# A change to a kernel

A Trainium2 kernel in raw Bass. Each change is traced through the code before it is run; then its result is given, and at the end why.

## The inputs

From the reference program:

~~~python
D_MODEL = 1024
BATCH = 1
SEQ = 512
DEPTH = 1
CHUNK = 64
D_MIX = D_MODEL
LRU_WIDTH = D_MIX // 4
LRU_HEADS = 4
LRU_HEAD_DIM = LRU_WIDTH // LRU_HEADS
CONV_WIDTH = 4
LRU_C = 8.0
FOX_WIDTH = D_MIX // 2
FOX_HEAD_DIM = 64
FOX_HEADS = FOX_WIDTH // FOX_HEAD_DIM
Q_BLOCK = 128
RWKV_WIDTH = D_MIX - LRU_WIDTH - FOX_WIDTH
RWKV_HEAD_DIM = 64
RWKV_HEADS = RWKV_WIDTH // RWKV_HEAD_DIM
DECAY_RANK = 32
AAA_RANK = 32
GATE_RANK = 64
N_GROUPS = 4
EXPERTS_PER_GROUP = 4
N_EXPERTS = N_GROUPS * EXPERTS_PER_GROUP
TOP_K = 2
D_EXPERT = 256
NORM_EPS = 1e-6
GN_EPS = 64e-5
LRU_COLS = 2 * LRU_WIDTH
FOX_COLS = 3 * FOX_WIDTH + FOX_HEADS
RWKV_COLS = 3 * RWKV_WIDTH + DECAY_RANK + AAA_RANK + GATE_RANK
D_IN = LRU_COLS + FOX_COLS + RWKV_COLS
DEPTH_2 = 2
CHUNK_2 = 128
RET_HEADS = 4
RET_QK_DIM = 128
RET_V_DIM = 256
RET_QK_WIDTH = RET_HEADS * RET_QK_DIM
RET_V_WIDTH = RET_HEADS * RET_V_DIM
GMLP_GROUPS = 4
GMLP_WIDTH = D_MODEL
GMLP_GROUP_DIM = GMLP_WIDTH // GMLP_GROUPS
def setup_inputs(seed=0):
    out = dict(first_inputs(seed))
    for name, value in second_inputs(seed + 1).items():
        if name != "x":
            out[name + "_2"] = value
    return out
def setup_inputs(seed=0):
    import zlib
    import numpy as np
    out = dict(_drawn_inputs(seed))
    spreads = {}
    factors = {'lru_ba': 8.0,
     'lru_bx': 8.0,
     'lru_norm_g': 3.165,
     'fox_qnorm_g': 3.039,
     'fox_knorm_g': 4.147,
     'fox_norm_g': 3.015,
     'rwkv_w2': 8.0,
     'rwkv_a0': 3.407,
     'rwkv_kk': 4.609,
     'rwkv_ka': 3.477,
     'rwkv_ln_g': 5.893,
     'rwkv_ln_b': 8.0,
     'norm2_g': 3.059,
     'router_gb': 3.899,
     'router_eb': 5.293,
     'b_ada_2': 3.19,
     'norm1_2': 8.0,
     'norm2_2': 6.185,
     'bs_gmlp_2': 4.513,
     'vnorm_gmlp_2': 28.388,
     'b_pool_2': 51.645,
     'pool_scale_2': 3.768,
     'final_norm_2': 7.975}
    for name, (base, spread) in spreads.items():
        noise = np.random.default_rng([zlib.crc32(name.encode()), seed]).standard_normal(out[name].shape)
        drawn = base * np.exp(spread * noise) if base else spread * noise
        out[name] = __import__('jax').numpy.asarray(drawn.astype(out[name].dtype))
    for name, factor in factors.items():
        out[name] = (out[name] * factor).astype(out[name].dtype)
    return out
~~~

## The kernel

This version passes the check below. Parts that the changes do not touch are left out, as marked.

~~~python
from contextlib import ExitStack, contextmanager
import concourse.bass as bass
import numpy as np
from concourse import mybir
F32 = mybir.dt.float32
F32R = mybir.dt.float32r
I32 = mybir.dt.int32
ALU = mybir.AluOpType
ACT = mybir.ActivationFunctionType
AX = mybir.AxisListType
P = 128
TOK = 512
# ... lines 13 to 22 left out
STAIRS = TB + GROUPS - 1
# ... lines 24 to 29 left out
L_Q, L_K, L_V, L_G = 0, 1, 2, 4
L_VS, L_BR0, L_U, L_P, L_BR1 = 6, 8, 12, 14, 16
L_POOL, L_Y2 = 20, 22
# ... lines 33 to 41 left out
CH = 64
# ... lines 43 to 54 left out
V1, V1_COLS = _places([
# ... lines 56 to 59 left out
    ("inv_count", 64), ("ranks", 4), ("blk_end", 3), ("blk_no", 3), ("step", STAIRS), ("step4", STAIRS),
# ... lines 61 to 77 left out
class Steps:
# ... lines 79 to 83 left out
    def __call__(self, ins, sem=None, value=None):
        if sem is None:
# ... lines 86 to 92 left out
    def loop(self, count, steps):
        base = self.n + self.own
        with self.eng.Fori(0, count) as i:
# ... lines 96 to 99 left out
def build(nc, t):
    with ExitStack() as whole:
# ... lines 102 to 109 left out
        h_hi = sb("h_hi", [P, KT, TOK], F32R)
        h_lo = sb("h_lo", [P, KT, TOK], F32R)
# ... lines 112 to 124 left out
        slab_done = [sem(f"slab_done{j}") for j in range(2)]
        slab_out = [sem(f"slab_out{j}") for j in range(2)]
# ... lines 127 to 137 left out
        norm_val, norm_hi, h_ready = sem("norm_val"), sem("norm_hi"), sem("h_ready")
        ahead_hi, ahead_lo, ahead_out = sem("ahead_hi"), sem("ahead_lo"), sem("ahead_out")
# ... lines 140 to 144 left out
        def v1(name, i=0, rows=slice(0, P)):
            return vec[rows, V1[name].start + i:V1[name].start + i + 1]
        def inner(eng, count, first=0):
            eng.sem_inc(loops_begun, 1)
            return eng.Fori(first, count)
        def split(act, m, j):
            act.wait_ge(raw_loaded[j], 16 * m + 16)
            if not isinstance(m, int) or m > 0:
                act.wait_ge(slab_done[j], m)
            act.copy(w_hi[j][:], raw[j][:]).then_inc(w_hi_ready[j], 1)
        def split_next(act, m, j):
            split(act, m + j, 1 - j)
        def remainder(pool, m, j):
            pool.wait_ge(w_hi_ready[j], m + 1)
            pool.tensor_tensor(w_lo[j][:], raw[j][:], w_hi[j][:].bitcast(F32),
                               ALU.subtract).then_inc(w_lo_ready[j], 1)
        FRONT = (slice(0, SLAB // 2), slice(SLAB // 2, SLAB))
        def split_front(act, m, e):
            act.wait_ge(raw_loaded[0], 16 * m + 16)
            act.copy(w_hi[0][:, FRONT[0]], raw[0][:, FRONT[0]]).then_inc(front_hi, 1)
            act.copy(w_hi[0][:, FRONT[1]], raw[0][:, FRONT[1]]).then_inc(w_hi_ready[0], 1)
        def remainder_front(pool, m, e):
            for u, ready, done in ((0, (front_hi, e), front_lo), (1, (w_hi_ready[0], m + 1), w_lo_ready[0])):
# ... lines 168 to 176 stand in the diff
                slab_piece(pe, 0, k, hi, lo)
        def slab_starts(pe, m, j):
            pe.wait_ge(w_lo_ready[j], m + 1)
            if not isinstance(m, int) or m > 0:
                pe.wait_ge(slab_out[j], m)
        def slab_rows(pe, m, j, hi, lo, ready=None):
            slab_starts(pe, m, j)
            for k in range(KT):
                if ready is not None:
                    pe.wait_ge(ready[0], ready[1] + k + 1)
                slab_piece(pe, j, k, hi, lo)
        def slab_piece(pe, j, k, hi, lo, at=None):
            for f in range(2):
                cols = slice(k * SLAB_COLS + f * P, k * SLAB_COLS + f * P + P)
                out = pd[(2 * j if at is None else at) + f][:]
                pe.matmul(out, w_hi[j][:, cols], hi[:, k], start=(k == 0), stop=False)
                pe.matmul(out, w_hi[j][:, cols], lo[:, k], start=False, stop=False)
                last = pe.matmul(out, w_lo[j][:, cols], hi[:, k], start=False, stop=(k == KT - 1))
            if k == KT - 1:
                last.then_inc(slab_done[j], 1)
        def pair_tokens(pe, m, hi, lo, between=None):
            slab_starts(pe, m, 0)
            for b in range(TB):
                if b == 2:
                    pe.wait_ge(slab_out[1], m)
                token_piece(pe, 0, b, hi, lo)
            if between is not None:
                between()
            pe.wait_ge(w_lo_ready[1], m + 1)
            for b in range(TB):
                token_piece(pe, 1, b, hi, lo)
        def token_piece(pe, j, b, hi, lo):
            toks = slice(b * P, (b + 1) * P)
            for n in range(KT // 2):
                k, cols = KT // 2 * j + n, slice(n * TOK, (n + 1) * TOK)
                pe.matmul(pd[b][:], hi[:, k, toks], w_hi[j][:, cols], start=(k == 0), stop=False)
                pe.matmul(pd[b][:], lo[:, k, toks], w_hi[j][:, cols], start=False, stop=False)
                last = pe.matmul(pd[b][:], hi[:, k, toks], w_lo[j][:, cols], start=False, stop=(k == KT - 1))
            if b == TB - 1:
                last.then_inc(slab_done[j], 1)
            elif j == 1 and b == 1:
                last.then_inc(token_half, 1)
        def norm_squares(act, sq, parts):
            for n in parts:
                act.activation(sq[:, 2 * n:2 * n + 2], xT[:, 2 * n:2 * n + 2], ACT.Square).then_inc(norm_sq, 1)
        def norm_scalar(act, u, sq, shift=None, first=0):
            norm_squares(act, sq, range(first, 4))
            norm_roots(act, u)
            norm_hi_part(act, u, sq, shift)
        def norm_roots(act, u):
# ... lines 227 to 234 stand in the diff
                if shift is None:
                    ins = act.copy(h_hi[:, k], sq[:, k])
# ... lines 237 to 242 stand in the diff
            for b in range(TB):
                last = pe.matmul(px[0][:, b:b + 1], tile[:, b * P:(b + 1) * P], ones[:, 0:1],
                                 start=(first and b == 0), stop=final, skip_group_check=True)
            return last
        def spread_inverse(pe, u):
            pe.wait_ge(norm_inv, spread_count(u))
            for b in range(TB):
                last = pe.matmul(px[3][:, b * P:(b + 1) * P], T[:, 1, b:b + 1].to_broadcast([P, P]), ident[:],
                                 start=True, stop=True)
            last.then_inc(norm_spread, 1)
        def norm_tensor(pe, u, sq):
            for n in range(4):
                pe.wait_ge(norm_sq, 4 * u + n + 1)
                for k in range(2 * n, 2 * n + 2):
                    last = token_sums(pe, sq[:, k], k == 0, k == KT - 1)
            last.then_inc(norm_sum, 1)
        def norm_add(dve, u, sq, added, which=(1, 2)):
            for n in which:
                dve.wait_ge(norm_sq, 4 * u + n + 1)
                dve.tensor_tensor(sq[:, 0:2], sq[:, 0:2], sq[:, 2 * n:2 * n + 2], ALU.add).then_inc(norm_added, 1)
                dve.wait_ge(norm_added, added - 2 + n)
        def slabs_to_x(pe, m, hi, lo, ready, u, sq, added, raised=None):
            for n in range(3):
                slab_rows(pe, m + n // 2, n % 2, hi, lo, ready if n == 0 else None)
            slab_starts(pe, m + 1, 1)
            for f in range(2):
                for k in range(KT):
                    cols = slice(k * SLAB_COLS + f * P, k * SLAB_COLS + f * P + P)
                    out = pd[2 + f][:]
                    pe.matmul(out, w_hi[1][:, cols], hi[:, k], start=(k == 0), stop=False)
                    pe.matmul(out, w_hi[1][:, cols], lo[:, k], start=False, stop=False)
                    last = pe.matmul(out, w_lo[1][:, cols], hi[:, k], start=False, stop=(k == KT - 1))
                    if raised is None and f == 1 and k == 6:
# ... lines 276 to 278 left out
                last.then_inc(slab_done[1] if f else half_done, 1)
            if raised is None:
# ... lines 281 to 283 left out
            for k in range(KT):
# ... lines 285 to 291 left out
                elif k == 3:
                    spread_inverse(pe, u)
                elif k == 4:
# ... lines 295 to 301 left out
        def shift_products(pe, e):
            pe.wait_ge(shift_ready, e + 1)
            for k in range(KT):
                for part in (w_hi[0], w_lo[0]):
                    last = pe.matmul(px[1][0:2, 0:SLAB_COLS], shift_parts[:, k],
                                     part[:, k * SLAB_COLS:(k + 1) * SLAB_COLS],
                                     start=(k == 0 and part is w_hi[0]), stop=(k == KT - 1 and part is w_lo[0]))
# ... lines 309 to 318 left out
        def raise_vector(dve, e, tiles, hi, lo, gain):
            for k in tiles:
                dve.wait_ge(ahead_hi, 8 * e + k + 1)
                dve.scalar_tensor_tensor(lo[:, k], xT[:, k], gain(k), hi[:, k].bitcast(F32), ALU.mult,
# ... lines 323 to 332 left out
        def ahead_product(dve, v, m, e):
            v(dve.tensor_copy(T[:, 2], px[3][:]))
            dve.wait_ge(shift_turned, e + 1)
            dve.tensor_copy(shift_out[:, 0:2], px[1][:, 0:2])
            dve.wait_ge(slab_done[0], m + 1)
            for f in range(2):
                dve.tensor_tensor(T[:, f], pd[f][:], T[:, 2], ALU.mult).then_inc(ahead_out, 1)
        def add_raise(dve, v, at, gate, u, sq, added, hi, lo, gain):
            e = u - 2
            for n in range(3):
                add_to_x(dve, v, at + n // 2, n % 2, 4 * (n // 2), gate)
                raise_vector(dve, e, (2 * n, 2 * n + 1), hi, lo, gain)
# ... lines 345 to 349 left out
            raise_vector(dve, e, (6, 7), hi, lo, gain)
# ... lines 351 to 384 left out
            act.wait_ge(slab_out[1], m + 2)
            act.activation(sq[:, 7], xT[:, 7], ACT.Square).then_inc(norm_sq, 1)
            raise_scalar(act, (7,), raised, gain)
            split(act, m + 2, 1)
            norm_roots(act, u)
        def by_half(buffer, f):
            return buffer[:].rearrange("p (k f n) -> p k f n", k=KT, f=2)[:, :, f]
        def remainder_halves(pool, m, e):
            for f, ready in ((0, (half_split, e + 1)), (1, (w_hi_ready[1], m + 1))):
                pool.wait_ge(*ready)
                ins = pool.tensor_tensor(by_half(w_lo[1], f), by_half(raw[1], f), by_half(w_hi[1], f).bitcast(F32),
                                         ALU.subtract)
            ins.then_inc(w_lo_ready[1], 1)
        def spread_root(dve, u):
            dve.wait_ge(norm_root, u + 1)
            dve.reciprocal(T[:, 1, 0:TB], T[:, 0, 0:TB]).then_inc(norm_inv, 1)
            dve.wait_ge(norm_spread, spread_count(u))
        def norm_vector(dve, v, u, sq, gain, shift=None, m=None):
            if m is not None and u == 2:
                shift_keep(dve, 0)
            spread_root(dve, u)
            norm_scaled(dve, u, sq, gain, shift, v, m)
        def norm_scaled(dve, u, sq, gain, shift=None, v=None, m=None):
# ... lines 408 to 414 stand in the diff
                                             ALU.mult).then_inc(norm_val, 1)
                if step == 0:
                    continue
                k = step - 1
                dve.wait_ge(norm_hi, 8 * u + k + 1)
                if shift is None:
                    ins = dve.tensor_tensor(h_lo[:, k], sq[:, k], h_hi[:, k].bitcast(F32), ALU.subtract)
                else:
# ... lines 423 to 428 stand in the diff
        def ada_dot(dve, slot, rounds, tiles, row, into):
            dve.wait_ge(ada_loaded[slot], 16 * rounds + 16)
            dve.tensor_tensor_reduce(tiles[slot], tiles[slot], row, 1.0, 0.0, ALU.mult, ALU.add,
                                     into).then_inc(ada_used, 1)
        Y = sb("Y", [P, KT, TOK])
        stage = ExitStack()
        M = sb("M", [P, 36, TOK], ctx=stage)
        fl = sb("fl", [P, TOK], ctx=stage)
        c1 = sb("c1", [P, C1_COLS], ctx=stage)
        blk = sb("blk", [P, P], ctx=stage)
        small = sb("small", [P, 88], ctx=stage)
        A = M[:, 0:8]
        B_dec, B_a, kk = M[:, 8:10], M[:, 10:12], M[:, 12:14]
        cum = M[:, 14:16]
        G = M[:, 4:12].rearrange("p a (t n) -> p (a t) n", t=2)
        g_out, bonus = M[:, 20:22], M[:, 22:24]
        QR = M[:, 24:28].rearrange("p (a b) n -> p a b n", a=2)
        b_s, k_s = M[:, 28:30], M[:, 30:32]
        CT, YS = b_s, k_s
        v_tok = M[:, 32:34].rearrange("p a (b c) -> p (a b) c", b=2)
        k_tok = M[:, 34:36].rearrange("p a (b c) -> p (a b) c", b=2)
        b_tok = M[:, 2:4].rearrange("p a (b c) -> p (a b) c", b=2)
        OT = M[:, 28:30]
# ... lines 452 to 582 left out
        def _(pool):
            pool.memset(fl[:], 0.0).then_inc(fl_in, 1)
            remainder(pool, 1, 0)
            with pool.Fori(3, IN1_PAIRS) as m:
                for j in range(2):
                    remainder(pool, m, j)
            pool.wait_ge(slab_done[1], IN1_PAIRS)
# ... lines 590 to 596 left out
            remainder(pool, IN1_PAIRS, 0)
        @block.tensor
        def _(pe):
# ... lines 600 to 603 left out
            slab_rows(pe, 0, 0, h_hi, h_lo, (h_ready, 0))
            def pieces(m, j, first, count):
                if first == 0:
                    slab_starts(pe, m, j)
                for k in range(first, first + count):
                    slab_piece(pe, j, k, h_hi, h_lo)
# ... lines 610 to 613 left out
            for n, (rows, done) in enumerate(((slice(0, 32), lora_w), (slice(32, 64), lora_a))):
                for j in range(2):
                    last = pe.matmul(px[2 * n + j][:], lora[rows, j * P:(j + 1) * P], T[rows, 3],
# ... lines 617 to 653 left out
            token_piece(pe, 0, 0, h_hi, h_lo)
# ... lines 655 to 657 left out
            token_piece(pe, 0, 1, h_hi, h_lo)
            pe.wait_ge(tr_out, 6)
            for b in range(TB):
# ... lines 661 to 665 left out
                for j in range(2):
                    for at, src in ((0, b_s), (2 * CH, k_s)):
                        for w, u, rows, toks in places:
                            pe.matmul(px[w][chunk_rows(u), j * 256 + at:j * 256 + at + 2 * CH], src[rows, j, toks],
                                      QR[rows, j, :, toks], start=True, stop=True)
                    for w, u, rows, toks in places:
                        last = pe.matmul(px[2 + w][chunk_rows(u), j * CH:(j + 1) * CH], QR[rows, j, 0, toks],
                                         b_s[rows, j, toks], start=True, stop=True)
# ... lines 674 to 678 left out
                token_piece(pe, b // 2, (b + 2) % 4, h_hi, h_lo)
            for b in range(2, TB):
                token_piece(pe, 1, b, h_hi, h_lo)
# ... lines 682 to 712 left out
            def late_pieces(first, count):
                for p in range(first, first + count):
# ... lines 715 to 719 left out
                    slab_piece(pe, j, k, h_hi, h_lo, at=2 if p < 24 else 0)
# ... lines 721 to 741 left out
            def chunk_w(c):
                b, u = c // 2, c % 2
                rows, toks = slice(u * CH, (u + 1) * CH), slice(c * CH, (c + 1) * CH)
                pe.wait_ge(seq_s_out, c + 1)
                for j in range(2):
                    pe.matmul(seq_wu[rows, j * P:(j + 1) * P], QR[:, j, 0, toks], S_bd[c % 2][:, j * P:(j + 1) * P],
                              start=(j == 0), stop=False, skip_group_check=True)
                for h in range(HEADS):
                    last = pe.matmul(seq_wu[rows, h * CH:(h + 1) * CH], G[rows, item(h, b), 2 * CH:3 * CH],
                                     v_tok[rows, b, h * CH:(h + 1) * CH], start=False, stop=(h == HEADS - 1),
# ... lines 752 to 755 left out
            def chunk_known(c):
                b, u = c // 2, c % 2
                rows = slice(u * CH, (u + 1) * CH)
                if c:
                    pe.wait_ge(seq_o_out, c)
                for j in range(2):
                    pe.matmul(seq_so[:, j * P:(j + 1) * P], k_tok[rows, b, j * P:(j + 1) * P],
                              v_tok[rows, b, j * P:(j + 1) * P], start=(j == 0), stop=False,
                              skip_group_check=True)
            def chunk_o(c):
                b, u = c // 2, c % 2
                rows, toks = slice(u * CH, (u + 1) * CH), slice(c * CH, (c + 1) * CH)
# ... lines 768 to 771 left out
                for h in range(HEADS):
                    pe.matmul(seq_so[64 * (h % 2):64 * (h % 2) + 64, out_cols(h)],
                              v_tok[rows, b, h * CH:(h + 1) * CH], G[rows, item(h, b), 3 * CH:4 * CH],
                              start=False, stop=False, skip_group_check=True)
                for h in range(HEADS):
                    last = pe.matmul(seq_so[64 * (h % 2):64 * (h % 2) + 64, out_cols(h)],
                                     U_sb[rows, h * CH:(h + 1) * CH], G[rows, item(h, b), CH:2 * CH],
                                     start=False, stop=(h == HEADS - 1), skip_group_check=True)
                last.then_inc(seq_o, 1)
            def chunk_u(c):
                b, u = c // 2, c % 2
                rows = slice(u * CH, (u + 1) * CH)
                pe.wait_ge(seq_w_out, c + 1)
                for h in range(HEADS):
                    last = pe.matmul(seq_wu[rows, 256 + h * CH:256 + (h + 1) * CH],
                                     XT[rows, b, h * CH:(h + 1) * CH],
                                     W_sb[rows, h * CH:(h + 1) * CH], start=(h == 0), stop=(h == HEADS - 1),
                                     skip_group_check=True)
                last.then_inc(seq_u, 1)
            def chunk_s(c):
                b, u = c // 2, c % 2
                rows = slice(u * CH, (u + 1) * CH)
                pe.wait_ge(seq_u_out, c + 1)
                for j in range(2):
                    last = pe.matmul(seq_so[:, j * P:(j + 1) * P], b_tok[rows, b, j * P:(j + 1) * P],
                                     U_sb[rows, j * P:(j + 1) * P], start=False, stop=(j == 1),
# ... lines 798 to 945 left out
        def _(act):
# ... lines 947 to 955 left out
            act.wait_ge(h_ready, 8)
            def store(m, j, dst):
                act.wait_ge(slab_done[j], m + 1)
# ... lines 959 to 963 left out
            act.wait_ge(slab_done[0], 1)
            act.copy(A[:, 6], pd[0][:])
            act.wait_ge(fl_in, 1)
            act.activation(fl[0:8], pd[1][0:8], ACT.Identity,
                           bias=v1("fox_fb", rows=slice(0, 8))).then_inc(slab_out[0], 1)
# ... lines 969 to 1016 left out
            def store_tokens(m, j):
                act.wait_ge(*((slab_done[1], m + 1) if j else (token_half, 1)))
# ... lines 1019 to 1021 left out
            def store_late(m, j, dst):
                act.wait_ge(slab_done[j], m + 1)
# ... lines 1024 to 1026 left out
            def store_gelu(m, j, dst):
                act.wait_ge(slab_done[j], m + 1)
# ... lines 1029 to 1192 left out
        def _(dve):
# ... lines 1194 to 1206 left out
            remainder(dve, 0, 0)
# ... lines 1208 to 1210 left out
            remainder(dve, 0, 1)
# ... lines 1212 to 1237 left out
            remainder(dve, 1, 1)
# ... lines 1239 to 1246 left out
            remainder(dve, 2, 0)
# ... lines 1248 to 1253 left out
            remainder(dve, 2, 1)
# ... lines 1255 to 1352 left out
            def chunk_w_out(c):
                rows = slice((c % 2) * CH, (c % 2 + 1) * CH)
                dve.wait_ge(seq_w, c + 1)
                v(dve.tensor_copy(W_sb[rows], seq_wu[rows, 0:256]), seq_w_out, c + 1)
            def chunk_u_out(c):
                rows = slice((c % 2) * CH, (c % 2 + 1) * CH)
# ... lines 1359 to 1361 left out
                v(dve.tensor_copy(U_sb[rows], seq_wu[rows, 256:512]), seq_u_out, c + 1)
# ... lines 1363 to 1517 left out
        acc_hi, acc_lo = flat(h_hi[:]), flat(h_lo[:])
# ... lines 1519 to 1546 left out
        moe_hi, moe_lo, moe_used, moe_silu, moe_hid, moe_turned, moe_hT_hi, moe_hT_lo = (
            sem("moe_" + n) for n in ("hi", "lo", "used", "silu", "hid", "turned", "hT_hi", "hT_lo"))
# ... lines 1549 to 1569 left out
        def y_scalar(act, m, j, func, n, yb, vb):
            act.wait_ge(slab_done[j], m + 1)
# ... lines 1572 to 1580 left out
        def t_raised(act, e):
            for f in range(2):
                act.wait_ge(ahead_out, 2 * e + f + 1)
# ... lines 1584 to 1589 left out
        def y_vector(dve, v, m, j, value, n, yb, vb, tj=None, wait=None):
            if wait is None:
# ... lines 1592 to 1594 left out
            tj = 2 * j if tj is None else tj
# ... lines 1596 to 1610 left out
        def add_to_x(dve, v, m, j, tile, gate=None, half=None, between=None):
            if half is None:
                dve.wait_ge(slab_done[j], m + 1)
            for f in range(2):
                if half is not None:
                    dve.wait_ge(*((slab_done[j], m + 1) if f else (half_done, half)))
                to = xT[:, bass.ds(tile + 2 * j + f, 1)]
                bank = pd[2 * j + f][:].unsqueeze(1)
                if gate is None:
# ... lines 1620 to 1623 left out
                if half is not None and f == 0:
                    ins.then_inc(half_out, 1)
                    if between is not None:
# ... lines 1627 to 1632 left out
        def _(sp):
# ... lines 1634 to 1647 left out
            for q in range(MOE_SLABS):
# ... lines 1649 to 1656 left out
                elif q < 2:
                    sp.wait_ge(w_lo_ready[q], LAYERS_AT)
                else:
                    for j in range(2):
                        sp.wait_ge(slab_done[j], LAYERS_AT)
# ... lines 1662 to 1667 left out
            def layer_loads(l, first):
                L = LAYERS_AT + LAYER_PAIRS * l
                base = ADA_FIRST + ADA_COLS * l
                with sp.Fori(first, L_BR0) as i:
# ... lines 1672 to 1688 left out
                with sp.Fori(L_BR0 + 1 + ADA_EARLY // 2, L_FF) as i:
                    load(L + i)
                sp.wait_ge(pooled, l + 1)
                with sp.Fori(0, FF_GROUPS) as q:
                    for slot in range(ADA_RING):
                        load(L + L_FF + 4 * q + slot)
                        sp.wait_ge(ada_used, base + ADA_RING * (ADA_EARLY - 1) + 4 * q + slot + 1)
                        sp.dma_start(ada_late[slot], t["ada"][bass.ds(ADA_COLS + 4 * q + slot, 1)]).then_inc(
                            ada_loaded[slot], 16)
            layer_loads(0, 1)
            layer_loads(1, 0)
            for j in range(2):
                sp.wait_ge(w_lo_ready[j], PAIRS)
                sp.dma_start(raw[j][:], t["slabs"][2 * PAIRS + j]).then_inc(raw_loaded[j], 16)
        @block.gpsimd
        def _(pool):
            remainder(pool, IN1_PAIRS, 1)
            for j in range(2):
                remainder(pool, IN1_PAIRS + 1, j)
            pool.wait_ge(logits, 1)
            pool.wait_ge(ht_done, KT)
            pool.wait_ge(place_ready, TB)
            pool.memset(acc, 0.0).then_inc(acc_zero, 1)
            for l in range(LAYERS):
                L = LAYERS_AT + LAYER_PAIRS * l
# ... lines 1714 to 1724 stand in the diff
                        remainder(pool, m, j)
                with pool.Fori(L + L_FF, L + LAYER_PAIRS) as m:
                    for j in range(2):
                        remainder(pool, m, j)
            remainder(pool, PAIRS, 0)
            remainder_halves(pool, PAIRS, 0)
        @block.tensor
        def _(pe):
            router_w = vec[:, V1["router_w"]].rearrange("p (k n) -> p k n", k=KT)
            blocks = [slice(b * P, (b + 1) * P) for b in range(TB)]
            def logit_piece(k):
                pe.wait_ge(norm_val, KT + k + 1)
                for b in range(TB):
                    last = pe.matmul(px[1][:, 20 * b:20 * b + 20], MG[:, k, blocks[b]], router_w[:, k],
                                     start=(k == 0 and b == 0), stop=(k == KT - 1), skip_group_check=True)
                if k == KT - 1:
                    last.then_inc(logits, 1)
            def turn_g(k):
                if k >= 2:
                    pe.wait_ge(h_ready, KT + k - 1)
                for b in range(TB):
                    last = pe.transpose(px[2 + k % 2][:, blocks[b]], MG[:, k, blocks[b]], ident[:])
                last.then_inc(ht_done, 1)
# ... lines 1748 to 1754 left out
            for n in range(4):
                m, j = IN1_PAIRS + n // 2, n % 2
                if n == 0:
                    slab_rows(pe, m, j, y_hi, y_lo, (y_ready, 0))
# ... lines 1759 to 1795 left out
            for n in range(2 * KT):
                src = (ht_hi, ht_lo)[n % 2]
                pe.wait_ge(h_ready, KT + n // 2 + 1)
# ... lines 1799 to 1819 left out
            def hidden_in(i):
                if i == 0:
                    return h_hi[:, :, 0:P], h_lo[:, :, 0:P]
# ... lines 1823 to 1825 left out
            def gate_up(x, part):
                i = x // PER_GROUP
                hi, lo = hidden_in(i)
# ... lines 1829 to 1837 left out
                for n in range(4):
# ... lines 1839 to 1842 left out
                    pe.matmul(pd[x % 2][:], hi[:, k], moe_w_hi[s][:, cols], start=(k == 0), stop=False)
                    pe.matmul(pd[x % 2][:], lo[:, k], moe_w_hi[s][:, cols], start=False, stop=False)
                    last = pe.matmul(pd[x % 2][:], hi[:, k], moe_w_lo[s][:, cols], start=False, stop=(k == KT - 1))
# ... lines 1846 to 1855 left out
            def down(x):
# ... lines 1857 to 1863 left out
                for kt in range(2):
                    hi, lo = hidT_hi[x % 2][:, kt * P:(kt + 1) * P], hidT_lo[x % 2][:, kt * P:(kt + 1) * P]
                    for n in range(2):
                        cols = slice(kt * D + n * TOK, kt * D + (n + 1) * TOK)
                        pe.matmul(pd[2 + n][:], hi, moe_w_hi[s][:, cols], start=(e == 0 and kt == 0), stop=False)
                        pe.matmul(pd[2 + n][:], lo, moe_w_hi[s][:, cols], start=False, stop=False)
                        last = pe.matmul(pd[2 + n][:], hi, moe_w_lo[s][:, cols], start=False,
# ... lines 1871 to 1873 left out
            def put_back(f, b):
                for src in (acc_hi, acc_lo):
                    last = pe.matmul(banks[f][:], src[:, b * D + f * P:b * D + (f + 1) * P], back[:, b],
                                     start=(b == 0 and src is acc_hi), stop=(b == TB - 1 and src is acc_lo))
# ... lines 1878 to 1899 left out
                put_back(f, TB - 1).then_inc(back_done, 1)
            pe.wait_ge(moe_x, 5)
            slab_starts(pe, LAYERS_AT, 0)
            for k in range(KT):
                pe.wait_ge(ahead_lo, k + 1)
                slab_piece(pe, 0, k, x_hi, x_lo)
                if k == 3:
                    shift_products(pe, 0)
                elif k == 5:
                    pe.wait_ge(norm_merged, 1)
                    token_sums(pe, O[:, 0], True, False)
                    token_sums(pe, O[:, 1], False, True).then_inc(norm_sum, 1)
                elif k == 6:
                    spread_inverse(pe, 2)
            shift_turn(pe, 0)
            for l in range(LAYERS):
                L = LAYERS_AT + LAYER_PAIRS * l
                yb = Y_LAYERS + Y_PER_LAYER * l
                def rows(at, hi, lo, ready=None, begin=0):
                    for n in range(begin, 4):
                        slab_rows(pe, L + at + n // 2, n % 2, hi, lo, ready if n == begin else None)
                def branch(at, y_at):
                    with inner(pe, 4) as i:
# ... lines 1923 to 1929 stand in the diff
                def head_norm(h):
                    for et in range(2):
                        pe.wait_ge(ret_sq, 8 * l + 2 * h + et + 1)
                        last = pe.matmul(px[2][:], ones[:], T[:, et], start=(et == 0), stop=(et == 1))
                    last.then_inc(ret_sum, 1)
                for h in range(HEADS):
                    q, k = QK[:, h], QK[:, 4 + h]
                    if h:
                        pe.wait_ge(ret_stored, 8 * l + 2 * h)
                    for c in range(TB):
                        s = slice(c * P, (c + 1) * P)
                        pe.matmul(px[0][:, s], k[:, s], q[:, s], start=True, stop=True)
                        last = pe.transpose(px[1][:, s], k[:, s], ident[:])
                    last.then_inc(ret_sc, 1)
                    if h:
                        head_norm(h - 1)
                    slab_starts(pe, L + L_G + h // 2, h % 2)
                    for piece in range(5):
                        slab_piece(pe, h % 2, piece, h_hi, h_lo)
                    if h == 0:
                        for j in range(2):
                            pe.wait_ge(slab_out[j], L + 4)
                    else:
# ... lines 1953 to 1959 left out
                    for piece in range(5, 7):
                        slab_piece(pe, h % 2, piece, h_hi, h_lo)
# ... lines 1962 to 1972 left out
                    slab_piece(pe, h % 2, KT - 1, h_hi, h_lo)
                pair_tokens(pe, L + L_VS, h_hi, h_lo, lambda: head_norm(HEADS - 1))
                pair_tokens(pe, L + L_VS + 1, h_hi, h_lo)
                branch(L_BR0, Y_G)
                for n in range(4):
                    slab_rows(pe, L + L_U + n // 2, n % 2, h_hi, h_lo)
# ... lines 1979 to 1988 left out
                    mix(k)
                for n in range(4):
                    slab_rows(pe, L + L_P + n // 2, n % 2, h_hi, h_lo)
                    for k in range(4, KT) if n == 0 else ():
                        mix(k)
                branch(L_BR1, Y_U)
                def pool_slab(n):
                    m, j = L + L_POOL + n, 1
                    slab_starts(pe, m, j)
                    if n:
                        pe.wait_ge(pool_act, 2 * l + 1)
                    for gi in range(2):
                        for et in range(2):
                            out = (pd if gi == 0 else px)[2 * j + et][:]
                            for kt in range(2):
                                cols = slice((2 * gi + kt) * SLAB_COLS + et * P,
                                             (2 * gi + kt) * SLAB_COLS + et * P + P)
                                k = 2 * (2 * n + gi) + kt
                                pe.wait_ge(y_ready, yb + Y_PIN + k + 1)
                                pe.matmul(out, w_hi[j][:, cols], y_hi[:, k], start=(kt == 0), stop=False)
                                pe.matmul(out, w_hi[j][:, cols], y_lo[:, k], start=False, stop=False)
                                last = pe.matmul(out, w_lo[j][:, cols], y_hi[:, k], start=False, stop=(kt == 1))
# ... lines 2011 to 2021 stand in the diff
                slab_rows(pe, L + L_Y2 + 1, 1, y_hi, y_lo)
                for j in range(2):
                    slab_rows(pe, L + L_Y2 + 2, j, y_hi, y_lo)
                slabs_to_x(pe, L + L_WOUT, h_hi, h_lo, (y_ready, yb + Y_MG), 3 + 2 * l, O, 4 * l + 4, (y_hi, y_lo))
                def up_down(q, last_group=False):
                    at = L + L_FF + 4 * q
                    begin = 1 if isinstance(q, int) and q == 0 else 0
                    for n in range(begin, 4):
                        slab_rows(pe, at + n // 2, n % 2, h_hi, h_lo,
                                  (h_ready, 8 * (2 * l + 3)) if begin and n == begin else None)
                    down_ready = (y_ready, yb + Y_FF + 8 * q)
                    if last_group:
                        slabs_to_x(pe, at + 2, y_hi, y_lo, down_ready, 4 + 2 * l, O, 4 * l + 6,
                                   (x_hi, x_lo) if l + 1 < LAYERS else None)
                        if l + 1 == LAYERS:
                            spread_inverse(pe, 4 + 2 * l)
                    else:
                        for n in range(4):
                            slab_rows(pe, at + 2 + n // 2, n % 2, y_hi, y_lo, down_ready if n == 0 else None)
                up_down(0)
                with inner(pe, FF_GROUPS - 1, 1) as q:
                    up_down(q)
                up_down(FF_GROUPS - 1, True)
        @block.scalar
        def _(act):
# ... lines 2047 to 2070 left out
            def moe_split(q):
# ... lines 2072 to 2074 left out
                elif q < 2:
                    act.wait_ge(slab_done[q], LAYERS_AT)
# ... lines 2077 to 2080 left out
            for n in range(2 * KT):
                act.wait_ge(gathered, n + 1)
                act.copy((h_hi, h_lo)[n % 2][:, n // 2], pd[n % 4][:]).then_inc(gath_out, 1)
# ... lines 2084 to 2090 left out
            for x in range(EXPERT_STEPS + 1):
# ... lines 2092 to 2100 left out
                elif x == 0:
# ... lines 2102 to 2122 left out
                if x % PER_GROUP in (1, 2) and i < STAIRS:
# ... lines 2124 to 2126 left out
                    src = (h_hi, h_lo)[half][:, :, bass.ds(at, P)]
# ... lines 2128 to 2141 left out
            for l in range(LAYERS):
# ... lines 2143 to 2148 left out
                def q_raised():
                    for f in range(2):
                        act.wait_ge(ahead_out, 2 * (2 * l) + f + 1)
# ... lines 2152 to 2160 left out
                def plain(m, j, k, func=ACT.Copy, scale=1.0, split_yet=True):
                    if split_yet:
                        split_next(act, m, j)
                    act.wait_ge(slab_done[j], m + 1)
# ... lines 2165 to 2167 left out
                def by_tokens(at, func, pairs_before, behind_first=None):
                    for n in range(2):
# ... lines 2170 to 2172 left out
                        if n == 0 and behind_first is not None:
                            behind_first()
                        for j in range(2):
                            act.wait_ge(*((slab_done[1], m + 1) if j else (token_half, pairs_before + n + 1)))
# ... lines 2177 to 2182 left out
                def branch_gate(m):
                    split_next(act, m, 0)
                    act.wait_ge(slab_done[0], m + 1)
# ... lines 2186 to 2203 left out
                for h in range(HEADS):
# ... lines 2205 to 2214 left out
                    act.wait_ge(slab_done[j], m + 1)
# ... lines 2216 to 2237 left out
                    branch_gate(L + L_BR0 + 1 + i)
                for n in range(4):
                    m, j = L + L_U + n // 2, n % 2
                    split_next(act, m, j)
                    if n == 2:
                        act.wait_ge(ada_used, ADA_FIRST + ADA_COLS * l + ADA_RING * ADA_EARLY)
                    act.wait_ge(slab_done[j], m + 1)
                    for f in range(2):
                        ins = act.activation(O[:, 2 * n + f], pd[2 * j + f][:], ACT.Gelu_apprx_tanh)
                    ins.then_inc(slab_out[j], 1)
                for n in range(4):
                    if n == 2:
                        act.wait_ge(mixed_out, 8 * l + 8)
                    plain(L + L_P + n // 2, n % 2, 2 * n)
                    for k in range(4 * n, 4 * n + 4) if n < 2 else ():
                        round_value(k, Y_U, VAL_U)
                branch(L_BR1)
                act.wait_ge(slab_out[1], L + L_BR1 + 4)
                act.wait_ge(pooled, l + 1)
                act.dma_start(c_row_late, t["c_row"].partition_broadcast(P)).then_inc(c_row_loaded, 16)
                m = L + L_POOL
                split_next(act, m, 0)
                round_scalar(act, O, yb + Y_PIN)
# ... lines 2261 to 2267 stand in the diff
                        act.wait_ge(y_ready, yb + Y_PIN + 2 * i + 2)
                    for f in range(2):
                        ins = act.activation(O[:, 2 * i + f], pd[f][:], ACT.Sigmoid)
                    ins.then_inc(slab_out[0], 1)
                def pool_out(n):
                    act.wait_ge(slab_done[1], m + n + 1)
                    if n:
                        act.wait_ge(y_ready, yb + Y_POUT + 4)
                    for gi in range(2):
                        for et in range(2):
                            ins = act.copy(T[:, 2 * gi + et], (pd if gi == 0 else px)[2 + et][:])
                        ins.then_inc(slab_out[1] if gi == 0 else pool_act, 1)
                    split_next(act, m + n + 1, 0)
                    for k in range(4):
                        act.wait_ge(y_val, vb + VAL_POUT + 4 * n + k + 1)
                        act.copy(y_hi[:, 4 * n + k], T[:, k]).then_inc(y_hi_ready, 1)
                def round_merged(i):
                    act.wait_ge(branch_part, 8 * l + 4 + i + 1)
                    for k in (2 * i, 2 * i + 1):
                        act.copy(h_hi[:, k], MG[:, k]).then_inc(y_hi_ready, 1)
                for n in range(2):
                    late_gate(n)
# ... lines 2290 to 2304 left out
                def up_down(q, last_group=False):
# ... lines 2306 to 2316 left out
                    elif last_group:
# ... lines 2318 to 2331 left out
        def _(dve):
            v = steps["vector"].again(dve)
            round_vector(dve, Y, 0)
            def turned_rest(k):
                dve.wait_ge(norm_hi, KT + k + 1)
                dve.tensor_tensor(ht_lo[:, :, k * P:(k + 1) * P], px[2 + k % 2][:].rearrange("p (b n) -> p b n", b=TB),
                                  ht_hi[:, :, k * P:(k + 1) * P].bitcast(F32), ALU.subtract).then_inc(h_ready, 1)
# ... lines 2339 to 2393 left out
            v(dve.tensor_tensor(past, wts("step", STAIRS).unsqueeze(2).to_broadcast([P, STAIRS, TB - 1]),
# ... lines 2395 to 2449 left out
            for x in range(EXPERT_STEPS + 1):
# ... lines 2451 to 2461 left out
                elif x == 0:
# ... lines 2463 to 2496 left out
            remainder(dve, LAYERS_AT, 0)
# ... lines 2498 to 2511 left out
            for l in range(LAYERS):
# ... lines 2513 to 2530 left out
                for n in range(8):
                    if n % 2 == 0:
                        dve.wait_ge(slab_out[(n // 2) % 2], L + L_Q + n // 4 + 1)
# ... lines 2534 to 2550 left out
                def remainders(tiles, y_at, lo=y_lo, hi=y_hi, src=O):
                    for k in tiles:
                        dve.wait_ge(y_hi_ready, y_at + k + 1)
                        dve.tensor_tensor(lo[:, k], src[:, k], hi[:, k].bitcast(F32),
# ... lines 2555 to 2578 left out
                def branch_product(at, i, part=None):
                    m = L + at + i
                    dve.wait_ge(slab_out[0], m + 1)
                    dve.wait_ge(slab_done[1], m + 1)
                    for f in range(2):
                        to = MG[:, bass.ds(2 * i + f, 1)]
                        dst = to if part is None else T[:, 2 + f:3 + f]
                        ins = dve.tensor_tensor(dst, T[:, f:f + 1], pd[2 + f][:].unsqueeze(1), ALU.mult)
                    if part is not None:
# ... lines 2588 to 2653 left out
                for n in range(2):
                    for gi in range(2):
# ... lines 2656 to 2658 left out
                        y_vector(dve, v, L + L_POOL + n, 1, scaled_value, 2 * n + gi, yb + Y_POUT, vb + VAL_POUT,
                                 tj=2 * gi, wait=(slab_out[1], L + L_POOL + n + 1) if gi == 0 else (pool_act, 2 * l + n + 1))
                def late_product(i, m, j):
                    dve.wait_ge(slab_out[0], L + L_POOL + i + 1)
                    dve.wait_ge(slab_done[j], m + 1)
# ... lines 2664 to 2669 left out
                for i, (m, j) in enumerate(((0, 1), (1, 1), (2, 0), (2, 1))):
                    late_product(i, L + L_Y2 + m, j)
                    if i:
                        remainders(range(0 if i == 1 else 2 * i, 2 * i + 2), yb + Y_MG, h_lo, h_hi, MG)
# ... lines 2674 to 2717 left out
    before, upto, eye = (a.astype(np.float32) for a in (cs < cq, cs <= cq, cs == cq))
# ... lines 2719 to 2748 left out
def lay_out(inputs):
# ... lines 2750 to 2803 left out
    step, blk_no = np.arange(STAIRS), np.arange(TB - 1)
# ... lines 2805 to 2807 left out
    put("step", np.broadcast_to(step, (P, STAIRS)))
    put("step4", np.broadcast_to(4 * step, (P, STAIRS)))
    put("step12", np.broadcast_to(12 * step, (P, STAIRS)))
# ... lines 2811 to 2848 left out
~~~

## The check

Each version is built for the chip and then run in the instruction-level simulator with its race detector on. The run must end, and the outputs must be finite and agree with the reference within bounds. A version can fail by a data race, a semaphore race, a deadlock, NaN or inf, wrong values, a read of memory that it has not written, or a refusal by the build. The simulator fills memory that was never written with NaN and refuses most reads of bytes that still belong to an earlier tile.

## Change 1, to the kernel above

~~~diff
--- before.py
+++ after.py
@@ -168,9 +168,9 @@
                 pool.wait_ge(*ready)
                 pool.tensor_tensor(w_lo[0][:, FRONT[u]], raw[0][:, FRONT[u]], w_hi[0][:, FRONT[u]].bitcast(F32),
                                    ALU.subtract).then_inc(done, 1)
-        def slab_rows_front(pe, m, e, hi, lo):
+        def slab_rows_front(pe, m, e, hi, lo, free=None):
             pe.wait_ge(front_lo, e)
-            pe.wait_ge(slab_out[0], m)
+            pe.wait_ge(*((slab_out[0], m) if free is None else free))
             for k in range(KT):
                 if k == KT // 2:
                     pe.wait_ge(w_lo_ready[0], m + 1)
@@ -227,8 +227,11 @@
             act.wait_ge(norm_sum, u + 1)
             act.activation(T[:, 0, 0:TB], px[0][:, 0:TB], ACT.Sqrt, bias=EPS, scale=1.0 / D).then_inc(norm_root, 1)
         def norm_hi_part(act, u, sq, shift, slab_behind=None, slab_out_raised=None):
+            by_halves = u == 2 and slab_behind is not None
             for k in range(KT):
-                if k == (5 if u == 2 else 6) and slab_behind is not None:
+                if k == 6 and by_halves:
+                    split_front(act, slab_behind, 1)
+                elif k == 6 and slab_behind is not None:
                     split(act, slab_behind, 0)
                     slab_out_raised()
                 act.wait_ge(norm_val, 8 * u + k + 1)
@@ -237,6 +240,8 @@
                 else:
                     ins = act.activation(h_hi[:, k], sq[:, k], ACT.Identity, bias=shift(k))
                 ins.then_inc(norm_hi, 1)
+            if by_halves:
+                slab_out_raised()
         def spread_count(u):
             return 1 if isinstance(u, int) and u == 0 else u
         def token_sums(pe, tile, first, final):
@@ -408,7 +413,7 @@
             for step in range(KT + 1):
                 if m is not None and u > 2 and step == 3:
                     shift_keep(dve, u - 2)
-                elif m is not None and step == 6:
+                elif m is not None and u > 2 and step == 6:
                     ahead_product(dve, v, m, u - 2)
                 if step < KT:
                     dve.scalar_tensor_tensor(sq[:, step], xT[:, step], gain(step), px[3][:], ALU.mult,
@@ -423,6 +428,8 @@
                     ins = dve.scalar_tensor_tensor(h_lo[:, k], sq[:, k], shift(k),
                                                    h_hi[:, k].bitcast(F32), ALU.add, ALU.subtract)
                 ins.then_inc(h_ready, 1)
+            if m is not None and u == 2:
+                ahead_product(dve, v, m, 0)
             dve.wait_ge(h_ready, 8 * u + 8)
         H = over("H", h_hi, 0, [P, 2 * KT, TOK])
         W = over("W", w_hi[0], 0, [P, 2 * KT, TOK])
@@ -1714,11 +1721,17 @@
                 if l:
                     remainder(pool, L, 0)
                 remainder(pool, L, 1)
-                with pool.Fori(L + 1, L + L_POOL + 1) as m:
+                if l == 0:
+                    pool.wait_ge(h_ready, 8 * 2 + 8)
+                    remainder_front(pool, L + 1, 1)
+                else:
+                    remainder(pool, L + 1, 0)
+                remainder(pool, L + 1, 1)
+                with pool.Fori(L + 2, L + L_POOL + 1) as m:
                     for j in range(2):
                         remainder(pool, m, j)
                 for n in (1, 2):
-                    remainder_front(pool, L + L_POOL + n, 2 * l + n)
+                    remainder_front(pool, L + L_POOL + n, 2 * l + n + 1)
                     remainder(pool, L + L_POOL + n, 1)
                 with pool.Fori(L + L_POOL + 3, L + L_FF) as m:
                     for j in range(2):
@@ -1923,7 +1936,12 @@
                         slab_rows(pe, L + at + i, 0, h_hi, h_lo)
                         pe.wait_ge(y_ready, yb + y_at + KT)
                         slab_rows(pe, L + at + i, 1, y_hi, y_lo)
-                rows(L_Q, h_hi, h_lo, (h_ready, 8 * (2 * l + 2)), 1)
+                slab_rows(pe, L, 1, h_hi, h_lo, (h_ready, 8 * (2 * l + 2)))
+                if l == 0:
+                    slab_rows_front(pe, L + 1, 1, h_hi, h_lo, (ahead_out, 2))
+                else:
+                    slab_rows(pe, L + 1, 0, h_hi, h_lo)
+                slab_rows(pe, L + 1, 1, h_hi, h_lo)
                 for n in range(2):
                     pair_tokens(pe, L + L_V + n, h_hi, h_lo)
                 pe.wait_ge(rotated, 8 * l + 8)
@@ -2011,11 +2029,11 @@
                     last.then_inc(slab_done[j], 1)
                 for n in range(2):
                     if n:
-                        slab_rows_front(pe, L + L_POOL + n, 2 * l + 1, h_hi, h_lo)
+                        slab_rows_front(pe, L + L_POOL + n, 2 * l + 2, h_hi, h_lo)
                     else:
                         slab_rows(pe, L + L_POOL + n, 0, h_hi, h_lo)
                     pool_slab(n)
-                slab_rows_front(pe, L + L_Y2, 2 * l + 2, h_hi, h_lo)
+                slab_rows_front(pe, L + L_Y2, 2 * l + 3, h_hi, h_lo)
                 pe.wait_ge(y_ready, yb + Y_POUT + KT)
                 slab_rows(pe, L + L_Y2, 1, y_hi, y_lo)
                 slab_rows(pe, L + L_Y2 + 1, 0, h_hi, h_lo)
@@ -2261,7 +2279,7 @@
                 def late_gate(i):
                     act.wait_ge(slab_done[0], m + i + 1)
                     if i < 2:
-                        split_front(act, m + i + 1, 2 * l + i + 1)
+                        split_front(act, m + i + 1, 2 * l + i + 2)
                     else:
                         split_next(act, m + i, 1)
                     if i < 2:
~~~

### Trace

1. Hunks in order.
 - `slab_rows_front` gains `free`, replacing its `slab_out[0]` wait when given.
 - `norm_hi_part`, for u == 2 with a slab behind, calls `split_front(act, slab_behind, 1)` at k == 6 instead of `split(act, slab_behind, 0)` at k == 5. It touches `w_hi[0]`, `front_hi` and `w_hi_ready[0]`.
 - `slab_out_raised()` moves behind the loop for that case.
 - `norm_scaled` moves `ahead_product` for u == 2 from step 6 to behind the loop. It touches `T`, `px[3]`, `px[1]`, `pd[0..1]` and `ahead_out`.
 - GpSimd handles slab pair L+1 separately: for l == 0 a wait on `h_ready` 24, then `remainder_front(pool, L + 1, 1)`. Its Fori starts at L+2, and later e values rise by one.
 - TensorE spells out `rows(L_Q, ...)`, with `slab_rows_front(pe, L + 1, 1, ..., (ahead_out, 2))` for l == 0. Later e values rise by one.
 - `late_gate` passes e one higher.

2. Do the front counts agree? `split_front` raises `front_hi` once per call. The ScalarE calls are the new one (1), layer 0's `late_gate(0)` and `late_gate(1)` (2, 3), then layer 1's (4, 5). GpSimd waits with e = 1, then 2*l + n + 1 = 2, 3 for l = 0 and 4, 5 for l = 1. TensorE waits `front_lo` at 1, then 2*l+2 and 2*l+3, which are 2, 3, 4, 5. These match. The argument e of `split_front` is unused in its body, so `split_front(act, m + i + 1, 2 * l + i + 2)` has no further effect.

3. Do the pair counts stay whole? `split_front` raises `w_hi_ready[0]` once, as `split` did. `remainder_front` raises `front_lo` for u = 0 and `w_lo_ready[0]` for u = 1. GpSimd covers L+1 (j = 0, 1), then L+2 to L+L_POOL, then the two front pairs. No pair is dropped or doubled. TensorE visits (L,1), (L+1,0), (L+1,1), the three slabs that `rows` gave with begin = 1.

4. Can the moved calls deadlock? DVE finishes its nine steps using `norm_hi` up to 8u+8, which ScalarE raises inside its own loop. Only then does ScalarE call `slab_out_raised`; `q_raised`, the callback this appears to be, waits on `ahead_out`. DVE's `ahead_product` needs `shift_turned` and `slab_done[0]` ≥ m+1. TensorE supplies the latter at piece 7, and issues `shift_turn(pe, 0)` before it enters the layer. TensorE's wait on `h_ready` 24 needs neither. GpSimd's wait on 24 precedes only its front work. No cycle shows in the printed lines.

5. Is `pd[0..1]` free when TensorE starts L+1? `ahead_out` ≥ 2 comes from the two DVE products reading `pd[0]` and `pd[1]`, raised on the instructions themselves. Slab L's accumulators have then been read, so `free` is a sound replacement. `T[:, 0]` and `T[:, 1]` are then read by `q_raised`. The rotation on DVE waits `slab_out[0]` ≥ L+1 for n = 0, the first count after that read.

6. Does `px[3]` still hold the spread inverse? `ahead_product` copies it later than before. The products printed between, those of piece 7 and of `slab_rows`, go to `pd`. `slab_rows_front` for L+1 waits `ahead_out` 2, which follows that copy on DVE.

7. Is `w_hi[0]` free when the new `split_front` writes it? The old call was `split`, which has `act.wait_ge(slab_done[j], m)`. That made ScalarE wait until TensorE had finished slab L in buffer 0. `split_front` has only `act.wait_ge(raw_loaded[0], 16 * m + 16)`, followed by two copies into `w_hi[0]`. In `late_gate` that gap is covered by `act.wait_ge(slab_done[0], m + i + 1)` in front. The new site prints no such wait.

8. Which earlier readers remain? TensorE runs, for `LAYERS_AT` in buffer 0: `slab_piece(pe, 0, k, x_hi, x_lo)` for k = 0..7. `shift_products` follows k = 3, the token sums follow k = 5, and `spread_inverse(pe, 2)` follows k = 6. Only then comes piece 7, whose last matmul raises `slab_done[0]`. Piece 7 reads `w_hi[0]` and `w_lo[0]` columns from 7*SLAB_COLS, which lie in `FRONT[1]`.

9. Does another chain put piece 7 before the copy? At k == 6 ScalarE has seen `norm_val` 8u+6 (k = 5). DVE raises it after `norm_spread`, and `norm_spread` comes from `spread_inverse`, issued before piece 7. Matmuls complete in order, by the Trainium skill's page on TensorE. The chain therefore covers pieces 0 to 6 and all shift products, which frees `FRONT[0]`. It does not reach piece 7. Formerly `ahead_product` at DVE step 6 also waited `slab_done[0]`, but for u == 2 it now follows the loop.

10. Does `raw_loaded[0]` bring the order? The body of `load` is left out. The printed final loads wait `w_lo_ready[j]`, the event after which `raw[j]` is no longer read. For slab L that is `remainder(dve, LAYERS_AT, 0)`, which precedes TensorE's use. Nothing printed makes a load wait on TensorE's end of slab L. The caller of `norm_hi_part` is left out too; the old `split` carried its own guard there.

11. Does the GpSimd wait repair the `w_lo[0]` side? `pool.wait_ge(h_ready, 8 * 2 + 8)` is met by the last `h_lo` step of the loop. `ahead_product`, with its `slab_done[0]` wait, comes after that step. So 24 says nothing of piece 7, which also reads `w_lo[0]`; the `FRONT[1]` subtract into `w_lo[0]` is unguarded likewise. The subtract's other wait, `w_hi_ready[0]`, follows the unguarded copy and adds nothing.

12. Could timing hide it? DVE and ScalarE do about six steps between the spread and the copy, while TensorE has six matmuls left, unless piece 7 is held by `ahead_lo`. The values would probably come out right. A detector that judges by semaphores still sees a write to `w_hi[0]` unordered with TensorE's reads.

13. Forecast. Counts, accumulator reuse and progress close. The open place is the ScalarE copy of `FRONT[1]` into `w_hi[0]` against TensorE's piece 7 of slab `LAYERS_AT`, with the GpSimd write of `w_lo[0]` as its twin. Both lost their order when `split` gave way to `split_front`. A data race is the expected first failure; the remaining doubt is an unseen wait in the omitted caller or in `load`.

Verdict before the run: it fails with a data race (chance of passing: 17 in 100).

### Result

The version failed with a data race.

~~~text
RaceCondition: Single-core race (core 0)
WRITE(sb_w_hi0) without proper synchronization with prior op READ(sb_w_hi0) which is PE instruction #3211, but this WRITE is only synchronized with PE instructions through #3209.
Prior Instruction I-7032 :  PE Matmult out=[dt.float32@pd0_set:[[512, 128], [1, 512]]] in=[dt.float32r@sb_x_lo_3842_set+3584:[[4096, 128], [1, 512]], dt.float32r@sb_w_hi0_set+1792:[[2048, 128], [1, 128]]] start_tensor_calc=False stop_tensor_calc=False tile_size=(128, 128) tile_position=(0, 0) 
Current Instruction I-14997 : ACT TensorCopy out=[dt.float32r@sb_w_hi0_set+1024:[[2048, 128], [1, 1024]]] in=[dt.float32@sb_raw0_set+1024:[[2048, 128], [1, 1024]]]  update:S[w_hi_ready0]++1
~~~

## Trying a fix

Step 9 found this: PE #3211 reads `w_hi[0]` from column 1792, piece 7, with `x_lo`; the ACT copy rewrites columns from 1024, `FRONT[1]`, ordered only through PE #3209. That copy needs `slab_done[0]` at `m`, which also orders step 11's `w_lo[0]` twin through `w_hi_ready[0]`.

~~~diff
--- before.py
+++ after.py
@@ -163,4 +163,5 @@
             act.wait_ge(raw_loaded[0], 16 * m + 16)
             act.copy(w_hi[0][:, FRONT[0]], raw[0][:, FRONT[0]]).then_inc(front_hi, 1)
+            act.wait_ge(slab_done[0], m)
             act.copy(w_hi[0][:, FRONT[1]], raw[0][:, FRONT[1]]).then_inc(w_hi_ready[0], 1)
         def remainder_front(pool, m, e):
~~~

The wait puts piece 7 before the `FRONT[1]` copy and, through `w_hi_ready[0]`, before GpSimd's subtract; `FRONT[0]` stays ahead of piece 7. In `late_gate` the same count has already been awaited. Piece 7 needs `ahead_lo`, not the moved `ahead_product`, so no cycle appears. No semaphore count changes. The left-out caller, assumed to pass the count that `split` used, and a second race behind the first are the remaining risks. Chance of passing: 84 in 100.

The patched version passed the check.

The run confirms that the one wait ends the reported race and that no second fault shows in the simulator; the patched version was not run on a chip. It cures the fault and gives up the overlap with piece 7 of the `FRONT[1]` copy and of what stands behind it on ScalarE, the `h_hi` copies for k = 6 and 7 included; in `late_gate` it adds no order. "`FRONT[0]` stays ahead of piece 7" is too strong: that copy may run before piece 7, but nothing orders it so.

## Why change 1 failed

The rule that decides the case is that an overwrite must be ordered after the last read of the bytes that it overwrites; it comes from the code and the message. Before the change, the `slab_done[j]` wait inside `split` protected these lines. The Trainium skill's overview calls unsynchronised access to the same memory by engines a real hazard, so a chip could compute with the next slab's weights (not run).

The trace in hindsight. The forecast was right, and by the true cause. Steps 7 to 9 decided it, and the message confirms them.

Steps 4 and 10 rested on left-out lines (the callback, the caller of `norm_hi_part`, the body of `load`). The failing run settles that no unseen wait orders this pair, and the passing run that the progress argued in step 4 survives the added wait. One sentence of step 4 is false as written: GpSimd's wait on 24 does not precede "only its front work", because every later `remainder` in GpSimd's program stands behind it too; the passing run shows that this causes no deadlock.

Step 12's "probably come out right" is a guess that no run tested. Step 11's twin, the GpSimd write of `w_lo[0]`, is not in the message. The patched version passes with no edit of GpSimd's lines: the `FRONT[1]` subtract waits on `w_hi_ready[0]`, now raised after the `slab_done[0]` wait.

To carry over. When one helper replaces another that refills a shared buffer, list the waits inside the old helper and check that each write of the new helper, through its own waits or those before its call site, is still ordered after the last read of the bytes that it overwrites. Of the reads of the engine on which it starts, an indirect chain covers only those of the instruction that starts it and those ordered before that instruction.
